# A change to a kernel

A Trainium2 kernel in Tile. Each change is traced through the code before it is run; then its result is given, and at the end why.

## The inputs

From the reference program:

~~~python
D_MODEL = 1024
BATCH = 1
SEQ = 256
DEPTH = 2
N_META = 16
CHUNK = 128
PAD = CHUNK - N_META
EPS = 1e-6
CONV_A_WIDTH = D_MODEL
CONV_A_K = 3
SSD_HEAD_DIM = 64
SSD_HEADS = D_MODEL // SSD_HEAD_DIM
SSD_INNER = SSD_HEADS * SSD_HEAD_DIM
SSD_GROUPS = 4
SSD_STATE = 128
SSD_CONV_K = 4
SSD_CONV_DIM = SSD_INNER + 2 * SSD_GROUPS * SSD_STATE
RET_HEADS = 4
RET_QK_DIM = 256
RET_V_DIM = D_MODEL // RET_HEADS
RET_WIDTH = RET_HEADS * RET_V_DIM
ROPE_BASE = 10000.0
SB_HEADS = 8
SB_HEAD_DIM = D_MODEL // SB_HEADS
SB_WIDTH = SB_HEADS * SB_HEAD_DIM
N_BRANCH = 4
BRANCH_WIDTH = D_MODEL
D_FF = ((8 * D_MODEL // 3 + 255) // 256) * 256
IN_SIZES = (
    CONV_A_WIDTH, CONV_A_WIDTH, CONV_A_WIDTH,
    SSD_INNER, SSD_CONV_DIM, SSD_HEADS,
    RET_HEADS * RET_QK_DIM, RET_HEADS * RET_QK_DIM,
    RET_WIDTH, RET_WIDTH,
    SB_WIDTH, SB_WIDTH, SB_WIDTH,
    N_BRANCH * D_MODEL,
)
IN_WIDTH = sum(IN_SIZES)
IN_SPLITS = tuple(np.cumsum(IN_SIZES)[:-1].tolist())
def setup_inputs(seed: int = 0) -> dict:
    key = jax.random.key(seed)
    ks = jax.random.split(key, 18)
    f32 = jnp.float32
    def nrm(k, shape, scale):
        return jax.random.normal(k, shape, f32) * scale
    dt0 = jnp.exp(jax.random.uniform(ks[6], (DEPTH, SSD_HEADS), f32, math.log(1e-3), math.log(1e-1)))
    return {
        'x': nrm(ks[0], (BATCH, SEQ, D_MODEL), 1.0),
        'meta': nrm(ks[1], (N_META, D_MODEL), 1.0),
        'w_in': nrm(ks[2], (DEPTH, D_MODEL, IN_WIDTH), D_MODEL ** -0.5),
        'conv_a': nrm(ks[3], (DEPTH, CONV_A_K, CONV_A_WIDTH), CONV_A_K ** -0.5),
        'ssd_conv_w': nrm(ks[4], (DEPTH, SSD_CONV_K, SSD_CONV_DIM), SSD_CONV_K ** -0.5),
        'ssd_conv_b': nrm(ks[5], (DEPTH, SSD_CONV_DIM), 0.02),
        'ssd_dt_bias': dt0 + jnp.log(-jnp.expm1(-dt0)),
        'ssd_a_log': jnp.log(jax.random.uniform(ks[7], (DEPTH, SSD_HEADS), f32, 1.0, 16.0)),
        'ssd_d': 1.0 + nrm(ks[8], (DEPTH, SSD_HEADS), 0.1),
        'ssd_norm': 1.0 + nrm(ks[9], (DEPTH, SSD_INNER), 0.02),
        'w_branch': nrm(ks[10], (DEPTH, N_BRANCH, BRANCH_WIDTH, D_MODEL), BRANCH_WIDTH ** -0.5),
        'w_out': nrm(ks[11], (DEPTH, D_MODEL, D_MODEL), D_MODEL ** -0.5),
        'w_ffn_in': nrm(ks[12], (DEPTH, D_MODEL, 2 * D_FF), D_MODEL ** -0.5),
        'w_ffn_out': nrm(ks[13], (DEPTH, D_FF, D_MODEL), D_FF ** -0.5),
        'norm_mix_pre': 1.0 + nrm(ks[14], (DEPTH, D_MODEL), 0.02),
        'norm_mix_post': 1.0 + nrm(ks[15], (DEPTH, D_MODEL), 0.02),
        'norm_ffn_pre': 1.0 + nrm(ks[16], (DEPTH, D_MODEL), 0.02),
        'norm_ffn_post': 1.0 + nrm(ks[17], (DEPTH, D_MODEL), 0.02),
    }
def setup_inputs(seed=0):
    import zlib
    import numpy as np
    out = dict(_drawn_inputs(seed))
    spreads = {}
    factors = {'ssd_norm': 3.81, 'norm_ffn_post': 3.22}
    for name, (base, spread) in spreads.items():
        noise = np.random.default_rng([zlib.crc32(name.encode()), seed]).standard_normal(out[name].shape)
        drawn = base * np.exp(spread * noise) if base else spread * noise
        out[name] = __import__('jax').numpy.asarray(drawn.astype(out[name].dtype))
    for name, factor in factors.items():
        out[name] = (out[name] * factor).astype(out[name].dtype)
    return out
~~~

## The kernel

This version passes the check below.

~~~python
import numpy as np
from contextlib import ExitStack
import concourse.bass as bass
import concourse.bacc as _bacc
import concourse.tile as tile
from concourse import mybir
from concourse.bass_utils import run_bass_kernel_spmd
F32 = mybir.dt.float32
F32R = mybir.dt.float32r
BF16 = mybir.dt.bfloat16
AF = mybir.ActivationFunctionType
ALU = mybir.AluOpType
P = 128
D = 1024
KT = 8
NMETA = 16
SEQ = 256
T = NMETA + SEQ
PADROWS = 112
DEPTH = 2
NTMP, NHOLD, NW = 10, 51, 5
BURST = 3
LATE, LATER = 2, 2
XW, XO = 320, 48
PS = {"mm": 4, "sc": 1, "ty": 3}
WARM0, WARM = 13, 8
FF = 2816
FT = FF // P
EPS = 1e-6
A_B, A_C, A_X, S_Z, S_XBC, S_DT = 0, 1024, 2048, 3072, 4096, 6144
R_Q, R_K, R_V, R_G = 6160, 7184, 8208, 9232
B_Q, B_K, B_V, GATE = 10256, 11280, 12304, 13328
STILE = [(0, 128), (128, 128), (256, 16)]
OFF = [0, 272, 416]
WID = 432
BR_CONV, BR_SSD, BR_RET, BR_SB = 0, 1, 2, 3
LNEXP = "natural_log_exp_and_others"
SETS = {AF.Exp: ("exp_and_others", LNEXP), AF.Ln: ("natural_log", LNEXP),
        AF.Tanh: ("exp_and_others", "silu_and_others"), AF.Silu: ("silu_and_others",)}
def plan():
    out = []
    def proj(l, col):
        out.append((("in", l, col), 0, KT))
    for l in range(DEPTH):
        def gu(n, m0=0, m1=KT):
            for m in range(m0, m1):
                proj(l, GATE + n * D + m * P)
                out.append((("br", l, n, m), 0, KT))
        def conv(m0, m1):
            for m in range(m0, m1):
                for base in (A_C, A_X, A_B):
                    proj(l, base + m * P)
        for h in range(8):
            for base in (B_K, B_Q, B_V):
                proj(l, base + h * P)
        conv(0, 2)
        proj(l, S_DT)
        for g in range(4):
            for col in (S_XBC + D + g * P, S_XBC + D + 512 + g * P,
                        S_XBC + 2 * g * P, S_XBC + (2 * g + 1) * P,
                        S_Z + 2 * g * P, S_Z + (2 * g + 1) * P):
                proj(l, col)
            gu(BR_SB, 2 * g, 2 * g + 2)
        for g in range(4):
            for base in (R_K, R_Q, R_V, R_G):
                proj(l, base + 2 * g * P)
                proj(l, base + (2 * g + 1) * P)
        conv(2, 5)
        gu(BR_SSD)
        conv(5, 8)
        gu(BR_RET)
        gu(BR_CONV)
        for m in range(KT):
            out.append((("out", l, m), 0, KT))
        for j in range(FT):
            out.append((("fi", l, j), 0, KT))
            out.append((("fi", l, FT + j), 0, KT))
        for m in range(KT):
            out.append((("fo", l, m), 0, 8))
            out.append((("fo", l, m), 8, 7))
            out.append((("fo", l, m), 15, 7))
    return out
def width(key):
    return 16 if key[0] == "in" and key[2] == S_DT else P
V_NPRE, V_NPOST, V_FPRE, V_FPOST = 0, 8, 16, 24
V_CA = 32
V_CW = 56
V_CB = 120
V_SN = 136
V_SD = 144
V_AL = 152
V_DB = 168
V_N = 169
C_MASK = 0
C_DEC = C_MASK + WID
C_COS = C_DEC + 4 * T
C_SIN = C_COS + T
C_ID = C_SIN + T
C_ONE = C_ID + P
C_NTRI = C_ONE + P
C_NONE = C_NTRI + P
C_UP = C_NONE + P
C_N = C_UP + T
def constants():
    c = np.zeros((P, C_N), np.float32)
    s = np.arange(P)[:, None]
    u = (np.arange(T)[None, :] >= s).astype(np.float32)
    for i, (t0, _) in enumerate(STILE):
        c[:, C_MASK + OFF[i]:C_MASK + OFF[i] + T - t0] = u[:, :T - t0]
    c[:, C_UP:C_UP + T] = u
    c[:, C_MASK:C_MASK + WID] *= 0.25
    rel = np.arange(T)[None, :] - s
    for h in range(4):
        lg = np.log(1.0 - 2.0 ** (-5.0 - h))
        c[:, C_DEC + h * T:C_DEC + (h + 1) * T] = np.where(
            rel >= 0, np.exp(lg * np.maximum(rel, 0)), 0.0) * (256 ** -0.5)
    inv = (np.float32(10000.0) ** (-np.arange(P, dtype=np.float32) / np.float32(P))).astype(np.float32)
    pos = (PADROWS + np.arange(T)).astype(np.float32)
    ang = (inv[:, None] * pos[None, :]).astype(np.float32).astype(np.float64)
    c[:, C_COS:C_COS + T] = np.cos(ang)
    c[:, C_SIN:C_SIN + T] = np.sin(ang)
    c[:, C_ID:C_ID + P] = np.eye(P)
    c[:, C_ONE:C_ONE + P] = 1.0
    c[:, C_NTRI:C_NTRI + P] = -np.tril(np.ones((P, P)))
    c[:, C_NONE:C_NONE + P] = -1.0
    import ml_dtypes
    b = np.zeros((P, 2 * P), np.float32)
    b[:, :P] = np.eye(P)
    b[:, P:] = np.where(s >= np.arange(P)[None, :], -1e30, 0.0)
    return c, b.astype(ml_dtypes.bfloat16)
def pack(x, meta, w_in, conv_a, ssd_conv_w, ssd_conv_b, ssd_dt_bias, ssd_a_log, ssd_d,
         ssd_norm, w_branch, w_out, w_ffn_in, w_ffn_out,
         norm_mix_pre, norm_mix_post, norm_ffn_pre, norm_ffn_post):
    A = lambda a: np.asarray(a, np.float32)
    w_in, w_branch, w_out = A(w_in), A(w_branch), A(w_out)
    w_ffn_in, w_ffn_out = A(w_ffn_in), A(w_ffn_out)
    steps = plan()
    w = np.zeros(sum(n * P * width(key) for key, _, n in steps), np.float32)
    off = 0
    for key, k0, nk in steps:
        kind, l = key[0], key[1]
        if kind == "in":
            col = key[2]
            src = w_in[l][:, col:col + width(key)]
        elif kind == "br":
            src = w_branch[l, key[2]][:, key[3] * P:(key[3] + 1) * P]
        elif kind == "out":
            src = w_out[l][:, key[2] * P:(key[2] + 1) * P]
        elif kind == "fi":
            src = w_ffn_in[l][:, key[2] * P:(key[2] + 1) * P]
        else:
            src = w_ffn_out[l][:, key[2] * P:(key[2] + 1) * P]
        src = src[k0 * P:(k0 + nk) * P].reshape(nk, P, -1).transpose(1, 0, 2)
        w[off:off + src.size].reshape(src.shape)[:] = src
        off += src.size
    hT = np.ascontiguousarray(
        np.concatenate([A(meta), A(x)[0]], axis=0).T.reshape(KT, P, T).transpose(1, 0, 2))
    vec = np.zeros((P, DEPTH, V_N), np.float32)
    for l in range(DEPTH):
        def put(c, a):
            a = A(a).reshape(-1, P).T
            vec[:, l, c:c + a.shape[1]] = a
        put(V_NPRE, norm_mix_pre[l])
        put(V_NPOST, norm_mix_post[l])
        put(V_FPRE, norm_ffn_pre[l])
        put(V_FPOST, norm_ffn_post[l])
        put(V_CA, conv_a[l])
        put(V_CW, ssd_conv_w[l])
        put(V_CB, ssd_conv_b[l])
        put(V_SN, ssd_norm[l])
        put(V_SD, np.repeat(A(ssd_d[l]), 64))
        vec[:, l, V_AL:V_AL + 16] = A(ssd_a_log[l])[None]
        vec[:16, l, V_DB] = A(ssd_dt_bias[l])
    c, b = constants()
    return {"w": w, "hT": hT, "vec": vec.reshape(P, DEPTH * V_N), "cst": c, "cstb": b}
def build(tc, a, depth=DEPTH):
    with ExitStack() as ctx:
        Trunk(ctx, tc, a).run(depth)
class Trunk:
    def __init__(self, ctx, tc, a):
        self.tc, self.nc, self.a = tc, tc.nc, a
        self.sb = ctx.enter_context(tc.tile_pool(name="sb", bufs=1))
        self.ps = ctx.enter_context(tc.tile_pool(name="ps", bufs=1, space=bass.MemoryType.PSUM))
        self.dr = ctx.enter_context(tc.tile_pool(name="dr", bufs=2, space=bass.MemoryType.DRAM))
        self.n = 0
        self.steps = plan()
        self.step = 0
        self.woff = 0
        self.nw = 0
        self.pending = []
        self.last_table = None
        self.set = None
        self.weights_after = {}
    def t(self, tag, shape, bufs, dt=F32):
        self.n += 1
        return self.sb.tile(shape, dt, tag=tag, bufs=bufs, name=f"{tag}_{self.n}")
    def tmp(self):
        return self.t("tmp", [P, T], NTMP)
    def hold(self, dt=F32):
        return self.t("hold", [P, T], NHOLD, dt)
    def wide(self, dt=F32):
        return self.t("wide", [P, WID], 6, dt)
    def psum(self, tag):
        self.n += 1
        return self.ps.tile([P, 512], F32, tag=tag, bufs=PS[tag],
                            name=f"{tag}_{self.n}")
    def table(self, ins):
        if self.last_table is not None:
            self.order(ins, self.last_table)
        self.last_table = ins
    def order(self, ins, before):
        self.tc.add_manual_dep(
            ins.ins, before.ins.name,
            mybir.DependencyInfo(mybir.DependencyClass.NoSync, mybir.DependencyReason.DATA),
            reason="order")
    def act(self, out, in_, f, **kw):
        if self.set not in SETS[f]:
            self.set = SETS[f][0]
        self.table(self.nc.scalar.activation(out, in_, f, **kw))
    def table_set(self, name):
        if self.set != name:
            self.set = name
            self.table(self.nc.scalar.preload_act_table_set(name))
    def weights(self, key):
        nc = self.nc
        k, k0, nk = self.steps[self.step]
        assert k == key, (k, key)
        self.step += 1
        n = nk * P
        with self.tc.high_priority(offset=1000000):
            raw = self.t("raw", [P, KT * P], 3)
            nc.sync.dma_start(
                raw[:, :n],
                self.a["w"][self.woff:self.woff + P * n].rearrange("(p f) -> p f", p=P))
            w1 = self.t("w1", [P, KT * P], NW, F32R)
            w2 = self.t("w2", [P, KT * P], NW, F32R)
            self.nw += 1
            self.loads.pop(self.nw, lambda: None)()
            parts = 4 if self.nw <= 2 else 1
            for i in range(parts):
                c = slice(i * n // parts, (i + 1) * n // parts)
                ins = nc.scalar.activation(w1[:, c], raw[:, c], AF.Copy)
                if self.nw in self.weights_after and i == 0:
                    self.order(ins, self.weights_after.pop(self.nw))
                nc.vector.tensor_tensor(w2[:, c], raw[:, c], w1[:, c].bitcast(F32), ALU.subtract)
        self.woff += P * n
        return w1, w2, k0, nk
    def mm(self, ps, w, k, x1, x2, c0, nk, passes=(0, 1, 2)):
        w1, w2, k0, n = w
        a1 = w1[:, (k - k0) * P:(k - k0 + 1) * P]
        a2 = w2[:, (k - k0) * P:(k - k0 + 1) * P]
        b1, b2 = x1[k][:, c0:T], x2[k][:, c0:T]
        for p in passes:
            a, b = ((a1, b1), (a2, b1), (a1, b2))[p]
            self.nc.tensor.matmul(ps[:, c0:T], a, b, start=(k == 0 and p == 0),
                                  stop=(k == nk - 1 and p == 2))
    def narrow(self, ps, key):
        nc = self.nc
        n = KT * 16
        assert self.steps[self.step][0] == key
        self.step += 1
        with self.tc.high_priority(offset=1000000):
            raw = self.t("raw", [P, KT * P], 3)
            nc.sync.dma_start(
                raw[:, :n], self.a["w"][self.woff:self.woff + P * n].rearrange("(p f) -> p f", p=P))
        self.woff += P * n
        w = self.t("wdt", [P, n], 1)
        nc.vector.tensor_tensor(w.rearrange("p (k m) -> p k m", k=KT),
                                raw[:, :n].rearrange("p (k m) -> p k m", k=KT),
                                self.v(V_NPRE, KT).unsqueeze(2).broadcast_to([P, KT, 16]), ALU.mult)
        for k in range(KT):
            g = 64 * (k % 2)
            nc.tensor.matmul(ps[g:g + 16, :T], w[:, k * 16:(k + 1) * 16], self.h[k],
                             start=(k < 2), stop=(k >= KT - 2))
    def keep_warm(self, n):
        p = self.psum("ty")
        for _ in range(n):
            self.nc.tensor.matmul(p[:, :P], self.ones, self.ones, start=True, stop=True)
    def tick(self):
        for g in list(self.pending):
            if next(g, self) is self:
                self.pending.remove(g)
    def run_jobs(self, jobs, first=0, late=0):
        if first:
            group = jobs[:first]
            self.nw0 = self.nw
            pss = [self.psum("mm" if i < 3 else "sc") for i in range(first)]
            ws = [self.weights(j[0]) for j in group]
            with self.tc.manual_schedule(engines={mybir.EngineType.DVE, mybir.EngineType.Activation}):
                for k in range(KT):
                    add_up = self.operands(k)
                    for passes in ((0, 1), (2,)):
                        for (key, c0, nk, xs, evac), ps, w in zip(group, pss, ws):
                            self.mm(ps, w, k, xs()[0], xs()[1], c0, nk, passes)
                    add_up()
                if not late:
                    with self.tc.high_priority(offset=2000000):
                        self.norm_done()
            waiting = [(j[4], ps) for j, ps in zip(group, pss)]
            if not late:
                with self.tc.high_priority(offset=2000000):
                    for evac, ps in waiting:
                        evac(ps)
        for key, c0, nk, xs, evac in jobs[first:]:
            if late and len(waiting) > late:
                self.norm_done()
                for e, p in waiting:
                    e(p)
                late = 0
            ps = self.psum("mm")
            if width(key) < P:
                self.narrow(ps, key)
                evac(ps)
                continue
            self.tick()
            x1, x2 = xs()
            k = 0
            while k < nk:
                w = self.weights(key)
                for _ in range(w[3]):
                    self.mm(ps, w, k, x1, x2, c0, nk)
                    k += 1
            if late:
                waiting.append((evac, ps))
            else:
                evac(ps)
    def two(self, src, c0, scale=1.0):
        s1, s2 = self.hold(F32R), self.hold(F32R)
        nc = self.nc
        nc.scalar.activation(s1[:, c0:T], src[:, c0:T], AF.Copy, scale=scale)
        if scale == 1.0:
            nc.vector.tensor_tensor(s2[:, c0:T], src[:, c0:T], s1[:, c0:T].bitcast(F32), ALU.subtract)
        else:
            nc.vector.scalar_tensor_tensor(s2[:, c0:T], src[:, c0:T], scale,
                                           s1[:, c0:T].bitcast(F32), ALU.mult, ALU.subtract)
        return s1, s2
    def parts(self, src):
        s1, s2 = (self.t("tmp", [P, T], NTMP, F32R)[:, :src.shape[1]] for _ in range(2))
        self.nc.scalar.activation(s1, src, AF.Copy)
        self.nc.vector.tensor_tensor(s2, src, s1.bitcast(F32), ALU.subtract)
        return s1, s2
    def total(self, out, parts):
        ss = self.psum("ty")[:, :out.shape[1]]
        for i, s in enumerate(parts):
            self.nc.tensor.matmul(ss, self.onesr, s, start=(i == 0), stop=(i == 1))
        self.nc.vector.tensor_copy(out, ss)
    def rstd(self, out, ss, n, load=True):
        if load:
            self.table_set(LNEXP)
        self.act(out, ss, AF.Ln, bias=self.eps[:, 0:1], scale=1.0 / n)
        self.act(out, out, AF.Exp, scale=-0.5)
    def v(self, c, n=1):
        b = self.l * V_N + c
        return self.vec[:, b:b + n]
    def prenorm(self, c0, vcol, ready=None):
        nc = self.nc
        rr = slice(c0, T)
        x1s, x2s = [], []
        ss = []
        def operands(k):
            w = self.v(vcol + k)
            x1, x2 = (self.t(n, [P, XW], KT, F32R)[:, XO - self.c0:XO - self.c0 + T] for n in ("x1", "x2"))
            h = self.h[k]
            if ready is not None:
                scale, add = ready
                if k == 0:
                    scale(0)
                    add(0)
                    scale(1)
            nc.scalar.activation(x1[:, rr], h[:, rr], AF.Copy, scale=w)
            if ready is not None and k + 1 < KT:
                if k + 2 < KT:
                    scale(k + 2)
                add(k + 1)
            nc.vector.scalar_tensor_tensor(x2[:, rr], h[:, rr], w, x1[:, rr].bitcast(F32),
                                           ALU.mult, ALU.subtract)
            sq = self.tmp()
            if ready is None and k < KT - 1:
                ins = nc.gpsimd.tensor_tensor(sq[:, rr], h[:, rr], h[:, rr], ALU.mult)
            else:
                ins = nc.scalar.activation(sq[:, rr], h[:, rr], AF.Square)
            x1s.append(x1)
            x2s.append(x2)
            if k == KT - 1 and ready is not None:
                self.weights_after[self.nw0 + NW] = ins
            if k == 0:
                ss.append(self.psum("ty"))
            if ready is None:
                if k:
                    nc.gpsimd.tensor_tensor(ss[-1][:, rr], ss[-1][:, rr], sq[:, rr], ALU.add)
                else:
                    ss.append(sq)
                return lambda: None
            if k % 2 == 0:
                ss.append(sq)
            else:
                even = ss.pop()
                nc.vector.tensor_tensor(even[:, rr], even[:, rr], sq[:, rr], ALU.add)
                return lambda: nc.tensor.matmul(ss[0][:, rr], self.ones, even[:, rr],
                                                start=(k == 1), stop=(k == KT - 1))
            return lambda: None
        def norm_done():
            if ready is None:
                nc.tensor.matmul(ss[0][:, rr], self.ones, ss[1][:, rr], start=True, stop=True)
            self.rstd(r[:, rr], ss[0][:, rr], D)
            if ready is not None:
                self.weights_after[self.nw0 + NW + LATER] = self.last_table
        r = self.t("rstd", [P, T], 2)
        self.operands, self.norm_done = operands, norm_done
        self.x = (x1s, x2s)
        return r
    def postnorm_evac(self, c0, vcol, m):
        nc = self.nc
        r = slice(c0, T)
        def evac(ps):
            if m == 0:
                self.mix, self.sqsum = [], None
            mx = self.hold()
            sq = self.tmp()
            nc.scalar.activation(sq[:, r], ps[:, r], AF.Square)
            nc.scalar.activation(mx[:, r], ps[:, r], AF.Copy, scale=self.v(vcol + m))
            self.mix.append(mx)
            if m == 0:
                self.sqsum = sq
            elif m < KT - 1:
                s = self.tmp()
                nc.gpsimd.tensor_tensor(s[:, r], self.sqsum[:, r], sq[:, r], ALU.add)
                self.sqsum = s
            else:
                self.sqlast = sq
        return evac
    def postnorm(self, c0):
        nc = self.nc
        r = slice(c0, T)
        ss = self.psum("ty")
        nc.tensor.matmul(ss[:, r], self.ones, self.sqsum[:, r], start=True, stop=False)
        nc.tensor.matmul(ss[:, r], self.ones, self.sqlast[:, r], start=False, stop=True)
        self.keep_warm(WARM)
        rs = self.tmp()
        self.rstd(rs[:, r], ss[:, r], D)
        mix = self.mix
        def scale(m):
            nc.vector.tensor_tensor(mix[m][:, r], mix[m][:, r], rs[:, r], ALU.mult)
        def add(m):
            nc.vector.tensor_tensor(self.h[m][:, r], self.h[m][:, r], mix[m][:, r], ALU.add)
        return scale, add
    def softplus_part(self, z, tmp, bias=None):
        self.nc.scalar.activation(tmp, z, AF.Abs, bias=0.0 if bias is None else bias)
        self.act(tmp, tmp, AF.Exp, scale=-1.0)
        self.act(tmp, tmp, AF.Ln, bias=self.one[:z.shape[0], 0:1])
    def dt(self, ps):
        nc = self.nc
        H = 16
        db = self.v(V_DB)[:H]
        x = self.t("dt", [H, T], 3)
        nc.scalar.activation(x, ps[64:64 + H, :T], AF.Copy)
        nc.vector.tensor_tensor(x, ps[:H, :T], x, ALU.add)
        nc.vector.tensor_tensor(x, x, self.r[:H, :], ALU.mult)
        sp = self.t("dt", [H, T], 3)
        na = self.t("na", [P, H], 1)
        self.table_set(LNEXP)
        self.act(na, self.v(V_AL, 16), AF.Exp)
        self.softplus_part(x, sp, db)
        nc.vector.tensor_scalar(x, x, db, 0.0, ALU.add, ALU.max)
        nc.vector.tensor_tensor(x, x, sp, ALU.add)
        self.dsk = self.t("dsk", [P, 8], 2)
        nc.vector.tensor_scalar(self.dsk, self.v(V_SD, 8), 0.5, None, ALU.mult)
        def tok(src, tag):
            tp = self.psum("ty")
            for i, (t0, n) in enumerate(STILE):
                nc.tensor.transpose(tp[:n, i * H:(i + 1) * H], src[:, t0:t0 + n], self.ident[:H, :H])
            d = self.t(tag, [P, 3, H], 1)
            nc.gpsimd.memset(d, 0.0)
            nc.vector.tensor_copy(d[:, 0:2, :], tp[:, 0:2 * H].rearrange("p (a b) -> p a b", a=2))
            nc.vector.tensor_copy(d[:16, 2, :], tp[:16, 2 * H:3 * H])
            return d
        def rest():
            yield
            yield
            yield
            dt_tok = tok(x, "dt_tok")
            a_tok = self.t("a_tok", [P, 3, H], 1)
            nc.vector.scalar_tensor_tensor(a_tok, dt_tok, -1.0,
                                           na.unsqueeze(1).broadcast_to([P, 3, H]), ALU.mult, ALU.mult)
            self.dt_half = self.t("dt_half", [P, 3, H], 1)
            nc.vector.tensor_scalar(self.dt_half, dt_tok, 0.5, None, ALU.mult)
            yield
            yield
            ap = self.psum("ty")
            for i, (t0, n) in enumerate(STILE):
                nc.tensor.matmul(ap[:H, t0:T], a_tok[:n, i, :], self.upper[:n, :T - t0],
                                 start=(i == 0), stop=(i == 2))
            acs = self.t("dt", [H, T], 3)
            nc.vector.tensor_copy(acs, ap[:H, :T])
            self.n += 1
            self.acs_dram = self.dr.tile([H, T], F32, tag="scr", name=f"scr_{self.n}")
            nc.gpsimd.dma_start(self.acs_dram, acs)
            yield
            yield
            self.acs_tok = tok(acs, "acs_tok")
            self.acs0 = self.load_acs(0)
        self.pending.append(rest())
    def silu2(self, out, v):
        th = self.tmp()
        self.act(th[:, :v.shape[1]], v, AF.Tanh, scale=0.5)
        self.nc.vector.scalar_tensor_tensor(out, th[:, :v.shape[1]], 1.0, v, ALU.add, ALU.mult)
    def conv4(self, ps, ct, out, cs=0):
        nc = self.nc
        xr, v = self.tmp(), self.tmp()
        nc.vector.tensor_tensor(xr[:, cs:T], ps[:, cs:T], self.r[:, cs:T], ALU.mult)
        w = lambda i: self.v(V_CW + 16 * i + ct)
        nc.vector.tensor_scalar(v[:, cs:T], xr[:, cs:T], w(3), self.v(V_CB + ct), ALU.mult, ALU.add)
        for i in range(3):
            s = cs + 3 - i
            nc.vector.scalar_tensor_tensor(v[:, s:T], xr[:, cs:T - 3 + i], w(i), v[:, s:T],
                                           ALU.mult, ALU.add)
        self.silu2(out[:, cs:T], v[:, cs:T])
    def scaled_silu(self, ps, out):
        nc, r = self.nc, slice(self.c0, T)
        v = self.tmp()
        nc.vector.tensor_tensor(v[:, r], ps[:, r], self.r[:, r], ALU.mult)
        self.silu2(out[:, r], v[:, r])
    def jin(self, col, evac, c0=None):
        return (("in", self.l, col), self.c0 if c0 is None else c0, KT, lambda: self.x, evac)
    def ssd_jobs(self, g):
        u = {"xs": [], "z": []}
        self.ssd.append(u)
        def b(ps):
            u["b"] = self.hold()
            self.conv4(ps, 8 + g, u["b"])
        cs = max(self.c0 - 4, 0)
        def c(ps):
            u["c"] = self.hold()
            self.conv4(ps, 12 + g, u["c"], cs)
        def xs(i):
            def f(ps):
                t = self.hold()
                self.conv4(ps, 2 * g + i, t)
                u["xs"].append(t)
            return f
        def z(ps):
            t = self.hold()
            self.scaled_silu(ps, t)
            u["z"].append(t)
        return [self.jin(S_XBC + D + g * P, b, 0),
                self.jin(S_XBC + D + 512 + g * P, c, cs),
                self.jin(S_XBC + 2 * g * P, xs(0), 0),
                self.jin(S_XBC + (2 * g + 1) * P, xs(1), 0),
                self.jin(S_Z + 2 * g * P, z), self.jin(S_Z + (2 * g + 1) * P, z)]
    def regions(self):
        for i, (t0, n) in enumerate(STILE):
            l0 = max(t0, self.c0)
            yield i, t0, n, l0, OFF[i] + l0 - t0
    @staticmethod
    def both(sc, col, n, step=T):
        a = sc[:, col:col + n]
        return bass.AP(a.tensor, a.offset, [a.ap[0], [step, 2], [1, n]])
    def to_tok(self, srcs):
        nc = self.nc
        e = len(srcs)
        p01 = self.psum("ty")
        for i in range(2):
            for j, s in enumerate(srcs):
                nc.tensor.transpose(p01[:, (i * e + j) * P:(i * e + j + 1) * P],
                                    s[:, i * P:(i + 1) * P], self.ident)
        if e == 1:
            p2 = p01[:, 256:512]
        else:
            p2 = self.psum("ty")
        for j, s in enumerate(srcs):
            nc.tensor.transpose(p2[:16, j * P:(j + 1) * P], s[:, 256:T], self.ident)
        return p01, p2
    def load_acs(self, g):
        ab = self.t("acsb", [P, 4, T], 2)
        self.nc.gpsimd.dma_start(ab, self.acs_dram[4 * g:4 * g + 4, :].partition_broadcast(P))
        return ab
    def ssd_mix(self):
        nc, c0 = self.nc, self.c0
        rr = slice(c0, T)
        nab = self.acs0
        for g in range(4):
            u = self.ssd[g]
            b, c, xs, z = u["b"], u["c"], u["xs"], u["z"]
            ab = nab
            sc = self.psum("sc")
            for i, t0, n, l0, o in self.regions():
                nc.tensor.matmul(sc[:n, o:o + T - l0], b[:, t0:t0 + n], c[:, l0:T], start=True, stop=True)
            cb = self.wide()
            nc.vector.tensor_tensor(cb[:, c0:OFF[2]], sc[:, c0:OFF[2]], self.mask[:, c0:OFF[2]], ALU.mult)
            nc.vector.tensor_tensor(cb[:16, OFF[2]:], sc[:16, OFF[2]:WID], self.mask[:16, OFF[2]:], ALU.mult)
            yield
            xdt = self.t("tok", [P, 3, 256], 3)
            p01, p2 = self.to_tok(xs)
            nc.vector.tensor_tensor(
                xdt[:, 0:2, :].rearrange("p s (h e) -> p s h e", h=4),
                p01.rearrange("p (s h e) -> p s h e", s=2, h=4),
                self.dt_half[:, 0:2, 4 * g:4 * g + 4].unsqueeze(3).broadcast_to([P, 2, 4, 64]),
                ALU.mult)
            nc.vector.tensor_tensor(
                xdt[:16, 2, :].rearrange("p (h e) -> p h e", h=4),
                p2[:16, :256].rearrange("p (h e) -> p h e", h=4),
                self.dt_half[:16, 2, 4 * g:4 * g + 4].unsqueeze(2).broadcast_to([16, 4, 64]), ALU.mult)
            def decay(j):
                m = self.wide()
                for i, t0, n, l0, o in self.regions():
                    nc.vector.tensor_scalar(m[:, o:o + T - l0], ab[:, j, l0:T],
                                            self.acs_tok[:, i, 4 * g + j:4 * g + j + 1], 0.0,
                                            ALU.subtract, ALU.min)
                self.act(m[:, c0:WID], m[:, c0:WID], AF.Exp)
                nc.gpsimd.tensor_tensor(m[:, c0:OFF[2]], m[:, c0:OFF[2]], cb[:, c0:OFF[2]], ALU.mult)
                nc.vector.tensor_tensor(m[:16, OFF[2]:], m[:16, OFF[2]:], cb[:16, OFF[2]:], ALU.mult)
                return m
            def mix(i2, ms):
                yp = self.psum("ty")
                for i, t0, n, l0, o in self.regions():
                    for j2 in range(2):
                        j = 2 * i2 + j2
                        nc.tensor.matmul(yp[64 * j2:64 * j2 + 64, l0:T],
                                         xdt[:n, i, 64 * j:64 * j + 64], ms[j2][:n, o:o + T - l0],
                                         start=(i == 0), stop=(i == 2))
                y = xs[i2]
                nc.vector.scalar_tensor_tensor(y[:, rr], y[:, rr], self.dsk[:, 2 * g + i2:2 * g + i2 + 1],
                                               yp[:, rr], ALU.mult, ALU.add)
                nc.gpsimd.tensor_tensor(y[:, rr], y[:, rr], z[i2][:, rr], ALU.mult)
                sq = self.tmp()
                nc.scalar.activation(sq[:, rr], y[:, rr], AF.Square)
                return sq
            m01 = [decay(0), decay(1)]
            yield
            m23 = [decay(2), decay(3)]
            if g < 3:
                nab = self.load_acs(g + 1)
            yield
            sq0 = mix(0, m01)
            yield
            sq1 = mix(1, m23)
            nc.gpsimd.tensor_tensor(sq0[:, rr], sq0[:, rr], sq1[:, rr], ALU.add)
            parts = self.parts(sq0[:, rr])
            yield
            yield
            self.total(self.ms_ssd[:, g, rr], parts)
    def ssd_finish(self, out):
        nc, c0 = self.nc, self.c0
        rr = slice(c0, T)
        half = self.t("half", [P, 8], 2)
        nc.vector.tensor_scalar(half, self.v(V_SN, 8), 0.5, None, ALU.mult)
        self.rstd(self.ms_ssd[:, :, rr], self.ms_ssd[:, :, rr], 4 * 256)
        yield
        for g in range(4):
            for i in range(2):
                y = self.ssd[g]["xs"][i]
                nc.vector.scalar_tensor_tensor(y[:, rr], y[:, rr], half[:, 2 * g + i:2 * g + i + 1],
                                               self.ms_ssd[:, g, rr], ALU.mult, ALU.mult)
                out.append(self.two(y, c0))
                yield
    def sb_jobs(self, h):
        nc, c0 = self.nc, self.c0
        u = []
        def k(ps):
            u.append(self.hold())
            nc.vector.tensor_tensor(u[0], ps[:, :T], self.r, ALU.mult)
        def q(ps):
            u.append(self.hold())
            nc.vector.scalar_tensor_tensor(u[1][:, c0:T], ps[:, c0:T], float(P ** -0.5),
                                           self.r[:, c0:T], ALU.mult, ALU.mult)
        def v(ps):
            u.append(self.hold())
            nc.vector.tensor_tensor(u[2], ps[:, :T], self.r, ALU.mult)
            self.pending.append(self.sb_mix(h, u))
        return [self.jin(B_K + h * P, k, 0), self.jin(B_Q + h * P, q), self.jin(B_V + h * P, v, 0)]
    def sb_mix(self, h, u):
        nc, c0 = self.nc, self.c0
        k, q, vv = u
        yield
        sc = self.psum("sc")
        for i, t0, n, l0, o in self.regions():
            if i == 2:
                nc.tensor.matmul(self.both(sc, 0, P), self.identb,
                                 self.negb.unsqueeze(1).broadcast_to([P, 2, P]),
                                 start=False, stop=False, skip_group_check=True)
                nc.tensor.matmul(sc[:, 416:432], self.identb, self.negb[:, :16],
                                 start=False, stop=False, skip_group_check=True)
            nc.tensor.matmul(sc[:n, o:o + T - l0], k[:, t0:t0 + n], q[:, l0:T],
                             start=(i == 0), stop=False, skip_group_check=True)
        rng = slice(c0, WID)
        sp = self.wide()
        self.softplus_part(sc[:, rng], sp[:, rng])
        nc.vector.scalar_tensor_tensor(sp[:, rng], sc[:, rng], 0.0, sp[:, rng], ALU.max, ALU.add)
        s1, s2 = self.wide(F32R), self.wide(F32R)
        nc.scalar.activation(s1[:, rng], sp[:, rng], AF.Copy)
        nc.vector.tensor_tensor(s2[:, rng], sp[:, rng], s1[:, rng].bitcast(F32), ALU.subtract)
        vt = self.t("tok", [P, 3, 256], 3)
        p01, p2 = self.to_tok([vv])
        nc.vector.tensor_copy(vt[:, 0:2, :P], p01[:, :256].rearrange("p (a b) -> p a b", a=2))
        nc.vector.tensor_copy(vt[:16, 2, :P], p2[:16, :P])
        yield
        yield
        for s in (s1, s2):
            nc.tensor.matmul(sc[:, rng], self.ntri, s[:, rng], start=False, stop=False,
                             skip_group_check=True)
            nc.tensor.matmul(sc[:, 128:272], self.nones, s[:, 272:416], start=False, stop=False,
                             skip_group_check=True)
        for s in (s1, s2):
            nc.tensor.matmul(self.both(sc, 256, 16, 144), self.nones,
                             s[:, 416:432].unsqueeze(1).broadcast_to([P, 2, 16]), start=False, stop=s is s2,
                             skip_group_check=True)
        w = self.wide()
        self.act(w[:, rng], sc[:, rng], AF.Exp)
        yield
        yp = self.psum("ty")
        for i, t0, n, l0, o in self.regions():
            nc.tensor.matmul(yp[:, l0:T], vt[:n, i, :P], w[:n, o:o + T - l0],
                             start=(i == 0), stop=(i == 2))
        self.y_sb[h] = self.two(yp, c0)
    def ret_jobs(self, h):
        nc, c0 = self.nc, self.c0
        u = {"k": [], "q": [], "v": [], "g": []}
        half = []
        def lo(c):
            r = slice(c, T)
            def f(ps):
                a, b = self.tmp(), self.tmp()
                nc.vector.tensor_tensor(a[:, r], ps[:, r], self.cosr[:, r], ALU.mult)
                nc.vector.tensor_tensor(b[:, r], ps[:, r], self.sinr[:, r], ALU.mult)
                half.extend([a, b])
            return f
        def hi(name, cc):
            r = slice(cc, T)
            def f(ps):
                a, b = half
                half.clear()
                c, d = self.hold(), self.hold()
                nc.vector.tensor_tensor(c[:, r], ps[:, r], self.sinr[:, r], ALU.mult)
                nc.vector.tensor_tensor(d[:, r], ps[:, r], self.cosr[:, r], ALU.mult)
                nc.gpsimd.tensor_tensor(c[:, r], a[:, r], c[:, r], ALU.subtract)
                nc.gpsimd.tensor_tensor(d[:, r], b[:, r], d[:, r], ALU.add)
                u[name] = [c, d]
            return f
        def v(ps):
            t = self.hold()
            nc.vector.tensor_tensor(t, ps[:, :T], self.r, ALU.mult)
            u["v"].append(t)
        def g(ps):
            t = self.hold()
            self.scaled_silu(ps, t)
            u["g"].append(t)
            if len(u["g"]) == 2:
                self.ret.append(u["g"])
                self.pending.append(self.ret_mix(h, u))
        lo0, hi0 = R_K + 2 * h * P, R_K + (2 * h + 1) * P
        lo1, hi1 = R_Q + 2 * h * P, R_Q + (2 * h + 1) * P
        return ([self.jin(lo0, lo(0), 0), self.jin(hi0, hi("k", 0), 0),
                 self.jin(lo1, lo(c0)), self.jin(hi1, hi("q", c0))]
                + [self.jin(R_V + (2 * h + i) * P, v, 0) for i in range(2)]
                + [self.jin(R_G + (2 * h + i) * P, g) for i in range(2)])
    def ret_mix(self, h, u):
        nc, c0 = self.nc, self.c0
        rr = slice(c0, T)
        k, q, vs, gs = u["k"], u["q"], u["v"], u["g"]
        yield
        sc = self.psum("sc")
        for i, t0, n, l0, o in self.regions():
            for j in range(2):
                nc.tensor.matmul(sc[:n, o:o + T - l0], k[j][:, t0:t0 + n], q[j][:, l0:T],
                                 start=(j == 0), stop=(j == 1))
        s = self.wide()
        for i, t0, n, l0, o in self.regions():
            nc.vector.tensor_tensor(s[:n, o:o + T - l0], sc[:n, o:o + T - l0],
                                    self.dec[:n, h * T + l0 - t0:h * T + T - t0], ALU.mult)
        vt = self.t("tok", [P, 3, 256], 3)
        p01, p2 = self.to_tok(vs)
        mu = self.t("mu", [P, 3], 2)
        nc.vector.tensor_reduce(mu[:, 0:2], p01.rearrange("p (a b) -> p a b", a=2),
                                mybir.AxisListType.X, ALU.add)
        nc.vector.tensor_reduce(mu[:16, 2:3], p2[:16, :256], mybir.AxisListType.X, ALU.add)
        for i, (t0, n) in enumerate(STILE):
            src = p01[:, i * 256:(i + 1) * 256] if i < 2 else p2[:16, :256]
            nc.vector.tensor_scalar(mu[:n, i:i + 1], mu[:n, i:i + 1], -1.0 / 256, None, ALU.mult)
            nc.scalar.activation(vt[:n, i, :], src, AF.Identity, bias=mu[:n, i:i + 1])
        yield
        yield
        sqs = []
        for j in range(2):
            yp = self.psum("ty")
            for i, t0, n, l0, o in self.regions():
                nc.tensor.matmul(yp[:, l0:T], vt[:n, i, j * P:(j + 1) * P], s[:n, o:o + T - l0],
                                 start=(i == 0), stop=(i == 2))
            sq = self.tmp()
            nc.scalar.activation(sq[:, rr], yp[:, rr], AF.Square)
            nc.vector.tensor_tensor(gs[j][:, rr], yp[:, rr], gs[j][:, rr], ALU.mult)
            sqs.append(sq)
        nc.gpsimd.tensor_tensor(sqs[0][:, rr], sqs[0][:, rr], sqs[1][:, rr], ALU.add)
        parts = self.parts(sqs[0][:, rr])
        yield
        yield
        self.total(self.ms_ret[:, h, rr], parts)
    def ret_finish(self, out):
        nc, c0 = self.nc, self.c0
        rr = slice(c0, T)
        self.rstd(self.ms_ret[:, :, rr], self.ms_ret[:, :, rr], 256)
        yield
        for h in range(4):
            for j in range(2):
                g = self.ret[h][j]
                nc.gpsimd.tensor_tensor(g[:, rr], g[:, rr], self.ms_ret[:, h, rr], ALU.mult)
                out.append(self.two(g, c0, 0.5))
                yield
    def conv_jobs(self, m):
        nc, c0 = self.nc, self.c0
        cs = max(c0 - 2, 0)
        u = []
        def c(ps):
            u.append(self.hold())
            nc.vector.tensor_tensor(u[0][:, cs:T], ps[:, cs:T], self.r2[:, cs:T], ALU.mult)
        def x(ps):
            c, t = u[0], self.hold()
            u.append(t)
            nc.vector.tensor_tensor(c[:, cs:T], ps[:, cs:T], c[:, cs:T], ALU.mult)
            w = lambda i: self.v(V_CA + 8 * i + m)
            nc.vector.tensor_scalar(t[:, cs:T], c[:, cs:T], w(2), None, ALU.mult)
            for i in range(2):
                s = cs + 2 - i
                nc.vector.scalar_tensor_tensor(t[:, s:T], c[:, cs:T - 2 + i], w(i), t[:, s:T],
                                               ALU.mult, ALU.add)
            nc.gpsimd.tensor_tensor(t[:, c0:T], t[:, c0:T], self.r[:, c0:T], ALU.mult)
        def b(ps):
            t = u[1]
            nc.vector.tensor_tensor(t[:, c0:T], ps[:, c0:T], t[:, c0:T], ALU.mult)
            self.y_a.append(self.two(t, c0))
        return [self.jin(A_C + m * P, c, cs), self.jin(A_X + m * P, x, cs), self.jin(A_B + m * P, b)]
    def gate_jobs(self, n, ys, first=False, last=False):
        nc, c0 = self.nc, self.c0
        r = slice(c0, T)
        out = []
        for m in range(KT):
            u = []
            def gate(ps, u=u):
                th = self.tmp()
                u.append(th)
                nc.vector.tensor_tensor(th[:, r], ps[:, r], self.r[:, r], ALU.mult)
                self.act(th[:, r], th[:, r], AF.Tanh, scale=0.5)
            def up(ps, u=u, m=m):
                th = u[0]
                if first:
                    self.merged.append(self.hold())
                    nc.vector.scalar_tensor_tensor(self.merged[m][:, r], th[:, r], 1.0, ps[:, r],
                                                   ALU.add, ALU.mult)
                else:
                    nc.vector.scalar_tensor_tensor(th[:, r], th[:, r], 1.0, ps[:, r],
                                                   ALU.add, ALU.mult)
                    nc.gpsimd.tensor_tensor(self.merged[m][:, r], self.merged[m][:, r], th[:, r],
                                            ALU.add)
                if last:
                    self.merged[m] = self.two(self.merged[m], c0, 0.5)
            out.append(self.jin(GATE + n * D + m * P, gate))
            out.append((("br", self.l, n, m), c0, KT, self.pairs(ys), up))
        return out
    @staticmethod
    def pairs(ys):
        return lambda: ([ys[k][0] for k in range(len(ys))], [ys[k][1] for k in range(len(ys))])
    def ffn(self):
        nc, c0 = self.nc, self.c0
        r = slice(c0, T)
        rs = self.prenorm(c0, V_FPRE, self.postnorm(c0))
        fs, jobs = [], []
        for j in range(FT):
            u = []
            def gate(ps, u=u):
                s = self.tmp()
                u.append(s)
                nc.vector.tensor_tensor(s[:, r], ps[:, r], rs[:, r], ALU.mult)
                self.act(s[:, r], s[:, r], AF.Silu)
                nc.gpsimd.tensor_tensor(s[:, r], s[:, r], rs[:, r], ALU.mult)
            def up(ps, u=u):
                s = u[0]
                nc.vector.tensor_tensor(s[:, r], ps[:, r], s[:, r], ALU.mult)
                fs.append(self.two(s, c0))
            jobs.append((("fi", self.l, j), c0, KT, lambda: self.x, gate))
            jobs.append((("fi", self.l, FT + j), c0, KT, lambda: self.x, up))
        self.run_jobs(jobs, first=BURST)
        self.run_jobs([(("fo", self.l, m), c0, FT, self.pairs(fs), self.postnorm_evac(c0, V_FPOST, m))
                       for m in range(KT)])
    def layer(self, l):
        nc = self.nc
        self.l, self.c0 = l, (0 if l < DEPTH - 1 else NMETA)
        self.r = self.prenorm(0, V_NPRE, self.postnorm(0) if l else None)
        self.r2 = self.t("r2", [P, T], 1)
        self.cosr = self.t("cosr", [P, T], 1)
        self.sinr = self.t("sinr", [P, T], 1)
        self.ms_ssd = self.t("ms_ssd", [P, 4, T], 1)
        self.ms_ret = self.t("ms_ret", [P, 4, T], 1)
        self.merged, self.ssd, self.ret, self.y_a = [], [], [], []
        self.y_sb, y_ret, y_ssd = {}, [], []
        def late(gen, after=()):
            while any(g in self.pending for g in after):
                yield
            yield from gen
        jobs = []
        for h in range(8):
            jobs += self.sb_jobs(h)
        self.run_jobs(jobs[:8], first=BURST if l else 1, late=0 if l else LATE)
        nc.gpsimd.tensor_tensor(self.r2, self.r, self.r, ALU.mult)
        nc.gpsimd.tensor_tensor(self.cosr, self.r, self.cos, ALU.mult)
        nc.gpsimd.tensor_tensor(self.sinr, self.r, self.sin, ALU.mult)
        self.run_jobs(jobs[8:])
        conv = [j for m in range(KT) for j in self.conv_jobs(m)]
        self.run_jobs(conv[:6] + [self.jin(S_DT, self.dt, 0)])
        jobs = []
        gates = self.gate_jobs(BR_SB, self.y_sb, first=True)
        for g in range(4):
            jobs += self.ssd_jobs(g) + gates[4 * g:4 * g + 4]
        self.run_jobs(jobs)
        assert not self.pending
        mix = self.ssd_mix()
        self.pending.append(mix)
        jobs = []
        for h in range(4):
            jobs += self.ret_jobs(h)
        self.run_jobs(jobs)
        self.pending.append(late(self.ssd_finish(y_ssd), [mix]))
        self.pending.append(late(self.ret_finish(y_ret), list(self.pending)))
        self.run_jobs(conv[6:15] + self.gate_jobs(BR_SSD, y_ssd) + conv[15:])
        assert not self.pending
        self.run_jobs(self.gate_jobs(BR_RET, y_ret) + self.gate_jobs(BR_CONV, self.y_a, last=True))
        assert not self.pending
        c0 = self.c0
        self.run_jobs([(("out", l, m), c0, KT, self.pairs(self.merged),
                        self.postnorm_evac(c0, V_NPOST, m))
                       for m in range(KT)])
        self.ffn()
    def run(self, depth):
        nc, a = self.nc, self.a
        self.vec = self.t("vec", [P, DEPTH * V_N], 1)
        cst = self.t("cst", [P, C_N], 1)
        cb = self.t("cstb", [P, 2 * P], 1, BF16)
        nc.scalar.dma_start(self.vec, a["vec"])
        h = self.t("h", [P, KT, T], 1)
        self.h = [h[:, k, :] for k in range(KT)]
        def load_h():
            for k in range(0, KT, 2):
                nc.sync.dma_start(h[:, k:k + 2, :], a["hT"][:, k:k + 2, :])
        def load_cst():
            nc.sync.dma_start(cst, a["cst"])
            nc.sync.dma_start(cb, a["cstb"])
            nc.vector.tensor_copy(self.ntri, cst[:, C_NTRI:C_NTRI + P])
            nc.vector.tensor_copy(self.onesr, cst[:, C_ONE:C_ONE + P])
            nc.vector.tensor_copy(self.nones, cst[:, C_NONE:C_NONE + P])
        self.loads = {1: load_h, 4: load_cst}
        self.mask = cst[:, C_MASK:C_MASK + WID]
        self.dec = cst[:, C_DEC:C_DEC + 4 * T]
        self.cos = cst[:, C_COS:C_COS + T]
        self.sin = cst[:, C_SIN:C_SIN + T]
        self.upper = cst[:, C_UP:C_UP + T]
        self.ident = cst[:, C_ID:C_ID + P]
        self.ones = self.t("ones", [P, P], 1)
        nc.gpsimd.memset(self.ones, 1.0)
        self.ntri = self.t("ntri", [P, P], 1, F32R)
        self.onesr = self.t("onesr", [P, P], 1, F32R)
        self.nones = self.t("nones", [P, P], 1, F32R)
        self.identb, self.negb = cb[:, :P], cb[:, P:]
        self.eps = self.t("eps", [P, 1], 1)
        nc.gpsimd.memset(self.eps, EPS)
        self.one = self.ones[:, 0:1]
        with self.tc.manual_schedule(engines={mybir.EngineType.PE}):
            self.keep_warm(WARM0)
            for l in range(depth):
                self.layer(l)
            scale, add = self.postnorm(self.c0)
            with self.tc.manual_schedule(engines={mybir.EngineType.DVE}):
                scale(0)
                for k in range(KT):
                    if k + 1 < KT:
                        scale(k + 1)
                    add(k)
                    if k % 2:
                        e = (nc.sync, nc.scalar)[k // 2 % 2]
                        e.dma_start(a["outT"][:, k - 1:k + 1, :], h[:, k - 1:k + 1, NMETA:T])
def kernel(x, meta, w_in, conv_a, ssd_conv_w, ssd_conv_b, ssd_dt_bias, ssd_a_log, ssd_d,
           ssd_norm, w_branch, w_out, w_ffn_in, w_ffn_out,
           norm_mix_pre, norm_mix_post, norm_ffn_pre, norm_ffn_post):
    arrays = pack(x, meta, w_in, conv_a, ssd_conv_w, ssd_conv_b, ssd_dt_bias, ssd_a_log, ssd_d,
                  ssd_norm, w_branch, w_out, w_ffn_in, w_ffn_out,
                  norm_mix_pre, norm_mix_post, norm_ffn_pre, norm_ffn_post)
    nc = _bacc.Bacc("TRN2", target_bir_lowering=False, num_devices=1)
    aps = {n: nc.dram_tensor(n, v.shape, mybir.dt.from_np(v.dtype), kind="ExternalInput").ap()
           for n, v in arrays.items()}
    aps["outT"] = nc.dram_tensor("outT", (P, KT, SEQ), F32, kind="ExternalOutput").ap()
    with tile.TileContext(nc) as tc:
        build(tc, aps)
    res = run_bass_kernel_spmd(nc, [arrays], core_ids=[0])
    out = np.asarray(res.results[0]["outT"])
    return np.ascontiguousarray(out.transpose(2, 1, 0)).reshape(1, SEQ, D)
~~~

## The check

Each version is built for the chip and then run in the instruction-level simulator with its race detector on. The run must end, and the outputs must be finite and agree with the reference within bounds. A version can fail by a data race, a semaphore race, a deadlock, NaN or inf, wrong values, a read of memory that it has not written, or a refusal by the build. The simulator fills memory that was never written with NaN and refuses most reads of bytes that still belong to an earlier tile. Tile gives a tile its slot at its first write; tiles of one tag take their slots in the order in which the code first writes them, while other ready work may be reordered; a deadlock over slots is found when the kernel is built.

## Change 1, to the kernel above

~~~diff
--- before.py
+++ after.py
@@ -18,10 +18,10 @@
 T = NMETA + SEQ
 PADROWS = 112
 DEPTH = 2
-NTMP, NHOLD, NW = 10, 51, 5
+NTMP, NHOLD, NW = 10, 44, 5
 BURST = 3
 LATE, LATER = 2, 2
-XW, XO = 320, 48
+XW, XO, HO = 320, 48, 16
 PS = {"mm": 4, "sc": 1, "ty": 3}
 WARM0, WARM = 13, 8
 FF = 2816
@@ -197,7 +197,7 @@
     def tmp(self):
         return self.t("tmp", [P, T], NTMP)
     def hold(self, dt=F32):
-        return self.t("hold", [P, T], NHOLD, dt)
+        return self.t("hold", [P, XW], NHOLD, dt)[:, HO - self.c0:HO - self.c0 + T]
     def wide(self, dt=F32):
         return self.t("wide", [P, WID], 6, dt)
     def psum(self, tag):
@@ -359,7 +359,6 @@
         ss = []
         def operands(k):
             w = self.v(vcol + k)
-            x1, x2 = (self.t(n, [P, XW], KT, F32R)[:, XO - self.c0:XO - self.c0 + T] for n in ("x1", "x2"))
             h = self.h[k]
             if ready is not None:
                 scale, add = ready
@@ -367,6 +366,7 @@
                     scale(0)
                     add(0)
                     scale(1)
+            x1, x2 = (self.t(n, [P, XW], KT, F32R)[:, XO - self.c0:XO - self.c0 + T] for n in ("x1", "x2"))
             nc.scalar.activation(x1[:, rr], h[:, rr], AF.Copy, scale=w)
             if ready is not None and k + 1 < KT:
                 if k + 2 < KT:
@@ -415,7 +415,7 @@
         def evac(ps):
             if m == 0:
                 self.mix, self.sqsum = [], None
-            mx = self.hold()
+            mx = self.t("x1", [P, XW], KT)[:, :T]
             sq = self.tmp()
             nc.scalar.activation(sq[:, r], ps[:, r], AF.Square)
             nc.scalar.activation(mx[:, r], ps[:, r], AF.Copy, scale=self.v(vcol + m))
~~~

### Trace

1. Hunks in order.
- `NHOLD` 51 → 44: slots of tag "hold".
- `HO = 16`: new column offset.
- `hold()`: shape [P, 272] → [P, 320], view starting at `HO - c0`, 272 wide.
- `operands`: the `x1, x2` tile() calls move below `scale(0)`, `add(0)`, `scale(1)`; tags "x1", "x2", 8 slots each.
- `postnorm_evac`: `mx` moves from "hold" to "x1", F32, columns 0..271.

2. View bounds. c0=0: columns 16..287. c0=16: columns 0..271. Both lie inside 320. Byte offsets 64 and 0 are element-aligned. Every user addresses the returned view, so indices keep their meaning.

3. SBUF. Old "hold": 51 × 1088 = 55488 B. New: 44 × 1280 = 56320 B, a growth of 832 B. New total in bytes: hold 56320, tmp 10880, wide 10368, raw 12288, w1+w2 40960, wdt 512, x1+x2 20480, rstd 2176, dt 3264, tok 9216, acsb 8704, r2/cosr/sinr 3264, ms 8704, vec 1352, cst 11392 (2848 columns), cstb 512, h 8704, ones/ntri/onesr/nones 2048, small tiles about 950. The sum is about 212100 against about 212992 (224 − 16 KiB). It fits by roughly 900 B; allocator padding is not printed.

4. `mx` in "x1", out jobs. Is a slot free at the first write? The eight "x1" slots hold the mixer operands, last read by the BR_CONV gate jobs. The "out" jobs read `self.pairs(self.merged)`, and PE runs in code order, so all eight readers precede them. m=0..7 take the eight slots. The "fo" jobs read `fs`; the FFN x1 tiles were last read by "fi" job 43. That suspicion is closed.

5. New `x1[k]` needs a `mix` slot freed by `add`. k=0: `scale(0)`, `add(0)` precede the ScalarE write of x1[0], freeing mix[0]. Trip k issues `add(k + 1)` before trip k+1 writes x1; k=6 issues `add(7)` ahead of x1[7]. Each write finds one released slot, under the manual DVE order too. Moving the tile() call alters nothing, since slots come at first write. `mx` is written on `r` and read on `r`. The final `postnorm` allocates no x1.

6. "hold" count, FFN. 22 × `two` = 44 tiles, all live until "fo" m=7. `merged` (16) is dead after the out jobs, and `mix` has left the tag. 44 = 44: exact fit. The old figure would be 44 + 8 `mx` = 52 against 51. Resolved: mx[7] is written after the last matmul reading `fs`, so 44 + 7 = 51. The constant matches, and the FFN set the old size.

7. "hold" count, mixer.
- After the SB heads: `y_sb` 16. conv[:6]: `y_a` 4 → 20.
- SSD groups: 6 each, `merged` 2 each. At the last `up`, 20 + 24 + 7 = 51 would be live if `y_sb` had only 16... recounted below.

8. Recount of step 7 with lifetimes. `y_sb`: 8 heads × 2 = 16, read by every `("br", l, BR_SB, m)` job through m=7, which is the last job of `jobs += self.ssd_jobs(g) + gates[4 * g:4 * g + 4]`. `y_a`: m=0,1 × 2 = 4, read in the BR_CONV jobs at the end. `b`, `c`, `xs`×2, `z`×2: 6 per group, read only in `ssd_mix`, which starts after `assert not self.pending`. `merged[m]`: live to the end. Running count: start 20; g=0: +6, +2 → 28; g=1 → 36; g=2 → 44; g=3: +6 → 50, merged[6] → 51; merged[7] is written after the last `y_sb` read. The peak is 51, again the passing constant. The trailing doubt in step 7 falls away: 16 is right and the count holds.

9. Where 44 breaks. After merged[5], at the end of g=2, all 44 slots are live. The next job is `S_XBC + D + 3P`; its evac does `u["b"] = self.hold()` and `conv4` writes it through `silu2`: the 45th tile. Which release could serve it?
- `y_sb` needs br jobs m=6,7. These come after the six g=3 SSD jobs in PE's `manual_schedule` order. "mm" has 4 PSUM slots, and g=3 has six jobs plus gate 6 before br 6.
- The evacs of `b`, `c`, `xs` first copy PSUM into "tmp" (`xr`, `v`), which frees the bank, so PE can advance a while. Each stalled evac keeps `v` and `th` (2 tmps); six keep 12 against `NTMP` = 10, and gate 6 needs another `th`. PSUM evacuation therefore stops.
- Independently, `up` for m=6 reads its PSUM bank into merged[6], whose first write is ordered after the six stalled "hold" writes.
- Gate 6 and gate 7 need tmps first-written after the stalled ones, so their banks stay held. With tmps exhausted at z(1), the banks of z(1), gate 6, br 6 and gate 7 fill all four "mm" slots, and br 7 gets none.
- `y_sb` is released only after br 7; the SSD tiles only in `ssd_mix`, later still on PE. The cycle is closed.

10. Weighing. Steps 2, 4, 5 and 6 close; space is tight but appears to fit. The slot cycle of step 9 arises in layer 0 on every schedule, so the build should report a deadlock. A space refusal is the lesser alternative.

Verdict before the run: it deadlocks (chance of passing: 4 in 100).

### Result

The version deadlocked.

~~~text
DeadlockException: Deadlock detected!
Tile acs_tok_1987_11486 (needed by I-11487, InstMemset from kernel.py::473) is waiting for a slot of tag 'acs_tok' of pool 'sb' (bufs=1); all of that tag's slots are held by acs_tok_341_1820.
Tile acsb_630_3463 (needed by I-3464, InstDMACopy from kernel.py::575) is waiting for a slot of tag 'acsb' of pool 'sb' (bufs=2); all of that tag's slots are held by acsb_342_1824, acsb_577_3172.
Tile hold_493_2708 (needed by I-2718, InstTensorScalarPtr from kernel.py::506) is waiting for a slot of tag 'hold' of pool 'sb' (bufs=44); all of that tag's slots are held by hold_111_587, hold_112_588, hold_136_724, hold_137_725, hold_161_861, hold_162_862, hold_186_998, hold_187_999, hold_211_1135, hold_212_1136, hold_236_1272, hold_237_1273, hold_252_1366, hold_253_1367, hold_262_1416, hold_263_1417, hold_272_1488, hold_273_1489, hold_285_1550, hold_293_1592, hold_301_1634, hold_313_1688, hold_321_1730, hold_331_1775, hold_346_1856, hold_356_1923, hold_361_1956, hold_369_1998, hold_377_2040 [cut]
Tile tmp_533_2914 (needed by I-2915, InstTensorTensor from kernel.py::521) is waiting for a slot of tag 'tmp' of pool 'sb' (bufs=10); all of that tag's slots are held by tmp_495_2710, tmp_496_2716, tmp_503_2752, tmp_504_2758, tmp_511_2794, tmp_512_2800, tmp_519_2836, tmp_520_2842, tmp_526_2877, tmp_527_2879.
Tile mm_550_3020 (needed by I-3027, InstMatmult from kernel.py::255) is waiting for a slot of tag 'mm' of pool 'ps' (bufs=4); all of that tag's slots are held by mm_528_2882, mm_535_2919, mm_540_2953, mm_545_2986.
Tile w1_597_3275 (needed by I-3277, InstActivation from kernel.py::242) is waiting for a slot of tag 'w1' of pool 'sb' (bufs=5); all of that tag's slots are held by w1_552_3023, w1_559_3063, w1_570_3123, w1_579_3176, w1_587_3222.
Tile raw_621_3412 (needed by I-3413, InstDMACopy from kernel.py::232) is waiting for a slot of tag 'raw' of pool 'sb' (bufs=3); all of that tag's slots are held by raw_596_3273, raw_601_3306, raw_609_3350.
[cut]
~~~

## Trying a fix

Step 9 found this: `hold_493`, needed by I-2718, is the 45th tile against bufs=44; ten tmp and four mm slots stall behind it. The `NHOLD` line set it off. A repair needs fewer live tiles at both 51-tile peaks, the second during BR_SSD; this one also narrows the slot.

~~~diff
--- before.py
+++ after.py
@@ -19,5 +19,5 @@
 PADROWS = 112
 DEPTH = 2
-NTMP, NHOLD, NW = 10, 44, 5
+NTMP, NHOLD, NW = 10, 48, 5
 BURST = 3
 LATE, LATER = 2, 2
@@ -61,5 +61,5 @@
                         S_Z + 2 * g * P, S_Z + (2 * g + 1) * P):
                 proj(l, col)
-            gu(BR_SB, 2 * g, 2 * g + 2)
+            gu(BR_SB, 3 * g, min(3 * g + 3, KT))
         for g in range(4):
             for base in (R_K, R_Q, R_V, R_G):
@@ -198,5 +198,5 @@
         return self.t("tmp", [P, T], NTMP)
     def hold(self, dt=F32):
-        return self.t("hold", [P, XW], NHOLD, dt)[:, HO - self.c0:HO - self.c0 + T]
+        return self.t("hold", [P, HO + T], NHOLD, dt)[:, HO - self.c0:HO - self.c0 + T]
     def wide(self, dt=F32):
         return self.t("wide", [P, WID], 6, dt)
@@ -909,5 +909,5 @@
         gates = self.gate_jobs(BR_SB, self.y_sb, first=True)
         for g in range(4):
-            jobs += self.ssd_jobs(g) + gates[4 * g:4 * g + 4]
+            jobs += self.ssd_jobs(g) + gates[6 * g:6 * g + 6]
         self.run_jobs(jobs)
         assert not self.pending
@@ -919,6 +919,9 @@
         self.run_jobs(jobs)
         self.pending.append(late(self.ssd_finish(y_ssd), [mix]))
-        self.pending.append(late(self.ret_finish(y_ret), list(self.pending)))
-        self.run_jobs(conv[6:15] + self.gate_jobs(BR_SSD, y_ssd) + conv[15:])
+        gates = self.gate_jobs(BR_SSD, y_ssd)
+        self.run_jobs(conv[6:15] + gates[:12])
+        assert not self.pending
+        self.pending.append(self.ret_finish(y_ret))
+        self.run_jobs(gates[12:] + conv[15:])
         assert not self.pending
         self.run_jobs(self.gate_jobs(BR_RET, y_ret) + self.gate_jobs(BR_CONV, self.y_a, last=True))
~~~

BR_SB gates now end before SSD group 3, so that peak falls to 45. Starting `ret_finish` after twelve BR_SSD gate jobs leaves three of its pairs beside `y_ssd`, a peak of 46; thirteen ticks cover its ten. FFN needs 44. 48 slots of 1152 B take 55296 B, below the passing 55488. Risks are an overlooked live tile, the plan order matching the jobs, and the untested reuse of x1 by `mx`. Chance of passing: 86 in 100.

The patched version passed the check.

The pass confirms that the lower counts with 48 slots let the build order the kernel, and that `mx` in "x1" holds; the patched version was not run on a chip. It cures the slot cycle. "A repair needs fewer live tiles at both 51-tile peaks" is unproven: a stalled write may wait for a later release. Given up: four of the seven slots that the change had cut, BR_SB gates beside SSD group 3, and `ret_finish` beside the first twelve BR_SSD gate jobs.

## Why change 1 failed

The rule comes from the check: a tile takes its slot at its first write, in code order within a tag. It holds the slot until its last use, for a "hold" tile its last reader. A wait for a slot is harmless as long as that reader can still run. Before the change, 51 slots covered both peaks of the mixer, so no evacuation had to wait on "hold" with tmps and PSUM banks in hand.

On a chip. The build stops while the instructions are being ordered, so no program exists and nothing reaches a chip.

The trace in hindsight. Step 8 is false where it says that the SSD tiles are read only in `ssd_mix` (step 9 repeats it for their release), but the `xs` tiles are also read in `ssd_finish`; that frees them later still and leaves the count unchanged. Step 9 decided it. The 51 of step 8 is the count without stalls and no proven minimum. The trace left out a second peak of 51, when `ret_finish` writes its last pair while `y_ssd` is live: 10 (`y_a`) + 16 (`y_ssd`) + 8 (`merged`) + 1 (`g`) + 16 (`y_ret`). Step 3 rested on allocator padding that is not printed; the message reports a deadlock and no space refusal. "The FFN set the old size" in step 6 was a guess, as the mixer count is also 51. The reuse of "x1" for `mx` in steps 4 and 5 stands unchanged in the patched version, which passed.

To carry over. When the slot count of a tag is cut to fit one phase, count the live tiles of that tag in every phase. Where the count is exceeded, follow what the stalled writers hold in other tags ("tmp" slots, PSUM banks) and check that the reader which releases a slot can still run.
